# A change to a kernel

A Trainium2 kernel in Tile for eight cores. Each change is traced through the code before it is run; then its result is given, and at the end why.

## The inputs

From the reference program:

~~~python
D_MODEL = 1024
BATCH = 1
SEQ = 512
DEPTH = 1
CHUNK = 64
N_META = 16
HEAD_DIM = 64
D_MIX = D_MODEL
A_HEADS = 8
A_KV_HEADS = 2
A_GROUP = A_HEADS // A_KV_HEADS
WINDOW = 128
WINDOW_CHUNKS = WINDOW // CHUNK
B_HEADS = 8
SB_BLOCK = 128
D_FF = 2816
EPS = 1e-6
A_Q = A_HEADS * HEAD_DIM
A_KV = A_KV_HEADS * HEAD_DIM
B_W = B_HEADS * HEAD_DIM
D_IN = A_Q + 2 * A_KV + 3 * B_W
kernel_name = "hymba_swa_sink_stickbreaking_macaron"
_drawn_inputs = setup_float32
def setup_float32(seed: int = 0) -> dict:
    key = jax.random.key(0)
    ks = jax.random.split(key, 20)
    f32 = jnp.float32
    def w(k, shape, fan_in):
        return jax.random.normal(k, shape, f32) * (fan_in ** -0.5)
    def gain(k, shape):
        return 1.0 + 0.05 * jax.random.normal(k, shape, f32)
    return {
        "x": jax.random.normal(ks[0], (BATCH, SEQ, D_MODEL), f32),
        "meta_tokens": jax.random.normal(ks[1], (N_META, D_MODEL), f32),
        "ffn1_norm_g": gain(ks[2], (DEPTH, D_MODEL)),
        "ffn1_w_gate": w(ks[3], (DEPTH, D_MODEL, D_FF), D_MODEL),
        "ffn1_w_up": w(ks[4], (DEPTH, D_MODEL, D_FF), D_MODEL),
        "ffn1_w_down": w(ks[5], (DEPTH, D_FF, D_MODEL), D_FF),
        "mix_norm_g": gain(ks[6], (DEPTH, D_MODEL)),
        "w_in": w(ks[7], (DEPTH, D_MODEL, D_IN), D_MODEL),
        "q_norm_g": gain(ks[8], (DEPTH, HEAD_DIM)),
        "k_norm_g": gain(ks[9], (DEPTH, HEAD_DIM)),
        "sinks": 0.5 * jax.random.normal(ks[10], (DEPTH, A_HEADS), f32),
        "attn_out_g": gain(ks[11], (DEPTH, A_Q)),
        "sb_out_g": gain(ks[12], (DEPTH, B_W)),
        "w_o": w(ks[13], (DEPTH, D_MIX, D_MODEL), D_MIX),
        "ffn2_norm_g": gain(ks[14], (DEPTH, D_MODEL)),
        "ffn2_w_gate": w(ks[15], (DEPTH, D_MODEL, D_FF), D_MODEL),
        "ffn2_w_up": w(ks[16], (DEPTH, D_MODEL, D_FF), D_MODEL),
        "ffn2_w_down": w(ks[17], (DEPTH, D_FF, D_MODEL), D_FF),
    }
def setup_float32(seed=0):
    import zlib
    import numpy as np
    out = dict(_drawn_inputs(seed))
    spreads = {}
    factors = {'q_norm_g': 2.834, 'ffn2_norm_g': 3.951, 'sinks': 5.575}
    for name, (base, spread) in spreads.items():
        noise = np.random.default_rng([zlib.crc32(name.encode()), seed]).standard_normal(out[name].shape)
        drawn = base * np.exp(spread * noise) if base else spread * noise
        out[name] = __import__('jax').numpy.asarray(drawn.astype(out[name].dtype))
    for name, factor in factors.items():
        out[name] = (out[name] * factor).astype(out[name].dtype)
    return out
def setup_inputs():
    return {k: jnp.asarray(v).astype(jnp.bfloat16) for k, v in setup_float32(0).items()}
~~~

## The kernel

This version passes the check below. Parts that the changes do not touch are left out, as marked.

~~~python
import heapq
import ml_dtypes
import numpy as np
import concourse.bass as bass
from concourse import mybir
G = [list(range(8))]
BF = mybir.dt.bfloat16
F32 = mybir.dt.float32
AF = mybir.ActivationFunctionType
OP = mybir.AluOpType
ET = mybir.EngineType
AX = mybir.AxisListType
ALL = ("core_a", "core_b", "hbm")
EPS = 1e-6
NEG = -1e30
ZMAX = 40.0
def input_shard_spec():
    return {
        "ffn1_w_gate": (None, None, ALL),
        "ffn1_w_up": (None, None, ALL),
        "ffn1_w_down": (None, ALL, None),
        "ffn2_w_gate": (None, None, ALL),
        "ffn2_w_up": (None, None, ALL),
        "ffn2_w_down": (None, ALL, None),
        "w_o": (None, None, ALL),
        "mix_norm_g": (None, ALL),
        "sinks": (None, ALL),
    }
def _alibi_table():
    q = np.arange(128)[:, None]
    c = np.arange(128)[None, :]
    t = np.zeros((128, 320), np.float32)
    for j in range(4):
        t[:, 16 * j : 16 * j + 16] = 16 + 128 * j + q - np.arange(16)[None, :]
    t[:, 64:192] = np.where((q < 64) & (c >= 64), (q + 128) - c, 1e30)
    t[:, 192:320] = np.where((q >= 64) | (c < 64), np.abs(q - c), 1e30)
    return t
def kernel(tc, ins, outs):
    nc = tc.nc
    out = outs[0]
    NTOK = (272, 256)
    bf = ml_dtypes.bfloat16
    ident_np = np.eye(128, dtype=np.float32)
    ki, qi = np.arange(128)[:, None], np.arange(128)[None, :]
    cb = np.zeros((128, 642), np.float32)
    cb[:, 0:128] = np.where(ki >= qi, NEG, 0.0)
# ... lines 47 to 57 left out
    with (
        tc.sbuf_pool(name="sb", bufs=1) as sb,
        tc.sbuf_pool(name="wk", bufs=2) as wk,
        tc.psum_pool(name="ps", bufs=1) as ps,
    ):
        def S(shape, dt, name):
            return sb.tile(shape, dt, name=name)
        def MM(name="mm"):
            return ps.tile([128, 512], F32, name=name, tag="mm", bufs=5)
        def ST(name="st"):
            return ps.tile([128, 512], F32, name=name, tag="st", bufs=1)
        def TR(name="tr"):
            return ps.tile([128, 1024], BF, name=name, tag="tr", bufs=1)
        mm = nc.tensor.matmul
        x_sb = S([128, 4, 1024], BF, "x_sb")
        meta = S([16, 1024], BF, "meta")
        x = ins["x"][0].rearrange("(t p) d -> p t d", p=128)
        w1g, w1u = S([128, 8, 352], BF, "w1g"), S([128, 8, 352], BF, "w1u")
        w2g, w2u = S([128, 8, 352], BF, "w2g"), S([128, 8, 352], BF, "w2u")
        w1d, w2d = S([128, 3, 1024], BF, "w1d"), S([128, 3, 1024], BF, "w2d")
        w_in = S([128, 8, 6, 64], BF, "w_in")
        w_o = S([128, 8, 128], BF, "w_o")
        vec1 = S([8, 128], BF, "vec1")
        vec = S([64, 128], BF, "vec")
        I = S([128, 128], BF, "I")[:]
# ... lines 83 to 91 left out
        ss1 = [S([128, 8, 3 - h], F32, f"ss1_{h}") for h in range(2)]
        att = [S([128, 8, 256], BF, f"att{h}") for h in range(2)]
        ssa = [S([128, 8, 4], F32, f"ssa_{h}") for h in range(2)]
        h2a = [S([128, 8, 256], BF, f"h2a{h}") for h in range(2)]
        ss2 = [S([128, 8, 2], F32, f"ss2_{h}") for h in range(2)]
        rcd = [[S([128, 1024], BF, f"rcd{h}_{t}") for t in range(2)] for h in range(2)]
        fin = [[S([64, 8, 256], BF, f"fin{h}_{t}") for t in range(2)] for h in range(2)]
        h2z = [S([128, 8, 128], BF, f"h2z{h}") for h in range(2)]
        shared = [*recv, *hg, *ss1, *att, *ssa, *h2a, *ss2, *rcd[0], *rcd[1], *fin[0], *fin[1]]
        mhalf = S([128, 1], F32, "mhalf")
        eps_c = S([128, 1], F32, "eps_c")
# ... lines 103 to 106 left out
        gqk = S([128, 1], F32, "gqk")
        halfI = S([128, 128], BF, "halfI")
        xn = [S([128, 8, NTOK[h]], BF, f"xn{h}") for h in range(2)]
        act1 = [S([128, 3, NTOK[h]], BF, f"act1_{h}") for h in range(2)]
        h1T = [S([128, 256], F32, f"h1T{h}") for h in range(2)]
        qT = [S([128, 256], BF, f"qT{h}") for h in range(2)]
        kT = [S([128, NTOK[h]], BF, f"kT{h}") for h in range(2)]
        vm = S([16, 128], BF, "vm")
        vt = [S([128, 128], BF, f"vt{j}") for j in range(4)]
        act2 = [S([128, 3, 256], BF, f"act2_{h}") for h in range(2)]
        MT = [(0, 128), (128, 128), (256, 96)]
        with tc.collective(replica_groups=G, shared_outs=[t[:] for t in shared], sems=22) as cc:
            sem_i = iter(cc.sems)
            def send(dst, src, **kw):
                s = next(sem_i)
                if not isinstance(dst, bass.AP):
                    dst = dst[:]
                inc = cc.remote_dma_broadcast_einops(dst, src, remote_sem=s, **kw)
                cc.wait_inc(s, inc, acquire=[dst])
            def rs_act(dst, src, w, add=EPS):
                t = wk.tile([128, w], F32, name=f"lnr{w}")
                nc.scalar.activation(t[:], src, AF.Ln, bias=eps_c[:])
                nc.scalar.activation(dst, t[:], AF.Exp, scale=-0.5)
            def rs_pool(dst, src, w, add=EPS):
                t = wk.tile([128, w], F32, name=f"pw{w}")
                nc.vector.tensor_scalar(t[:], src, add, None, OP.add)
                nc.gpsimd.tensor_tensor(dst, t[:], mhalf[:].broadcast_to([128, w]), OP.pow)
            D = nc.sync.dma_start
            D(out=x_sb[:, 0, :], in_=x[:, 0, :])
# ... lines 136 to 142 left out
            def load_down(t, w):
                D(out=t[:, 0:2, :], in_=w[0:256, :].rearrange("(k p) f -> p k f", p=128))
                D(out=t[0:96, 2, :], in_=w[256:352, :])
            load_down(w1d, ins["ffn1_w_down"][0])
            pid = nc.sync.partition_id()
            pid_pool = nc.gpsimd.partition_id()
            D(out=cst[:], in_=d_cb[:])
            nc.vector.memset(vec[:], 1.0)
# ... lines 151 to 157 left out
            for i, o in enumerate(offs):
                D(out=w_in[:, :, i, :], in_=wi[:, :, bass.ds(o, 64)])
            D(out=slope[:], in_=d_slope[bass.ds(pid * 128, 128), :])
            D(out=sink[:], in_=ins["sinks"][:].broadcast_to([128, 1]))
            D(out=ali[:], in_=d_ali[:])
            def gate(t):
                nc.vector.memset(t, 0.0)
            def load_w2(part):
                if part == 0:
                    gate(w2g[0:1, 0:1, 0:1])
                    D(out=w2g[:], in_=ins["ffn2_w_gate"][0].rearrange("(k p) f -> p k f", p=128))
                elif part == 1:
                    gate(w2u[0:1, 0:1, 0:1])
                    D(out=w2u[:], in_=ins["ffn2_w_up"][0].rearrange("(k p) f -> p k f", p=128))
                elif part == 2:
                    gate(w_o[0:1, 0:1, 0:1])
                    gate(w_o[64:65, 0:1, 0:1])
                    wo = ins["w_o"][0]
                    D(out=w_o[0:64], in_=wo[0:512].rearrange("(r p) f -> p r f", p=64))
                    D(out=w_o[64:128], in_=wo[512:1024].rearrange("(r p) f -> p r f", p=64))
                else:
                    gate(w2d[0:1, 0:1, 0:1])
                    gate(w2d[0:1, 2:3, 0:1])
                    load_down(w2d, ins["ffn2_w_down"][0])
            dm = S([128, 512], BF, "dm")
            wps = ps.tile([128, 512], F32, name="wps")
            def warm(n, w=512):
                for _ in range(n):
                    mm(wps[:, 0:w], dm[:, 0:128], dm[:, 0:w], start=True, stop=True)
            diag = [S([128, 128], BF, f"diag{i}") for i in range(5)]
            r32 = S([128, 5], F32, "r32")
            def stat(i):
                src, n = (x_sb[:, i, :], 128) if i < 4 else (meta[:], 16)
                ss = wk.tile([128, 3], F32, name="ssx", bufs=3)
                ja = wk.tile([128, 512], BF, name="ja")
                jb = wk.tile([128, 1024], BF, name="jb")
                if i == 4:
                    nc.scalar.activation(jb[0:n], src, AF.Square, accum_out=ss[0:n, 0:1])
                    nc.vector.tensor_scalar(ss[0:n, 2:3], ss[0:n, 0:1], 1024 * EPS, None, OP.add)
                else:
                    nc.vector.tensor_tensor_reduce(ja[0:n], src[:, 0:512], src[:, 0:512], 1.0, 0.0, OP.mult, OP.add, ss[0:n, 0:1])
                    nc.scalar.activation(jb[0:n, 0:512], src[:, 512:1024], AF.Square, accum_out=ss[0:n, 1:2])
                    nc.vector.scalar_tensor_tensor(ss[0:n, 2:3], ss[0:n, 0:1], 1024 * EPS, ss[0:n, 1:2], OP.add, OP.add)
                nc.gpsimd.tensor_tensor(r32[0:n, i : i + 1], ss[0:n, 2:3], mhalf[0:n], OP.pow)
            def mkdiag(i):
                n = 128 if i < 4 else 16
                nc.vector.tensor_scalar(diag[i][0:n, 0:n], I[0:n, 0:n], r32[0:n, i : i + 1], 32.0, OP.mult, OP.mult)
            def xt(h, i, c0, plan):
                for k0, nk, dve in plan:
                    p = MM("xt")
                    for k in range(nk):
                        mm(p[:, 128 * k : 128 * k + 128], x_sb[:, i, 128 * (k0 + k) : 128 * (k0 + k + 1)], diag[i][:], start=True, stop=True)
                    if dve:
                        nc.vector.tensor_tensor(xn[h][:, k0 : k0 + nk, c0 : c0 + 128], p[:, 0 : 128 * nk].rearrange("p (k t) -> p k t", k=nk), gT1[:, k0 : k0 + nk].unsqueeze(2).broadcast_to([128, nk, 128]), OP.mult)
                    else:
                        for k in range(nk):
                            nc.scalar.activation(xn[h][:, k0 + k, c0 : c0 + 128], p[:, 128 * k : 128 * k + 128], AF.Copy, scale=gT1[:, k0 + k : k0 + k + 1])
            def xt_meta():
                p = MM("xtm")
                for k in range(8):
                    mm(p[:, 16 * k : 16 * k + 16], meta[:, 128 * k : 128 * k + 128], diag[4][0:16, 0:16], start=True, stop=True)
                nc.vector.tensor_tensor(xn[0][:, :, 0:16], p[:, 0:128].rearrange("p (k t) -> p k t", k=8), gT1[:].unsqueeze(2).broadcast_to([128, 8, 16]), OP.mult)
            def gu_tile(p, wt, xin, n, m):
                o, w = MT[m]
                for k in range(8):
                    mm(p[0:w, 0:n], wt[:, k, o : o + w], xin[:, k, :], start=(k == 0), stop=(k == 7))
            sgt = {}
            def ffn1_gu(h, kind, m):
                n, w = NTOK[h], MT[m][1]
                p = MM("gu")
                gu_tile(p, w1g if kind == "g" else w1u, xn[h], n, m)
                if kind == "g":
                    t = wk.tile([128, 272], BF, name="sg", bufs=4)
                    sgt[h, m] = t
                    nc.scalar.activation(t[0:w, 0:n], p[0:w, 0:n], AF.Silu)
                else:
                    nc.vector.tensor_tensor(act1[h][0:w, m, :], p[0:w, 0:n], sgt[h, m][0:w, 0:n], OP.mult)
            dd = {}
            def down1(h, f):
                n = NTOK[h]
                if f == 0:
                    dd[h] = sb.tile([128, 8, n], BF, name=f"d1_{h}", tag="big", bufs=2)
# ... lines 240 to 250 left out
            def reduce1(h):
                n = NTOK[h]
                p = MM("red")
                o = n - 256
                if h == 0:
                    mm(p[:, 0:16], meta_own[:], I[0:16, 0:16], start=True, stop=False)
                for t in range(2):
                    mm(p[:, o + 128 * t : o + 128 * t + 128], x_own[:, 2 * h + t, :], I, start=h == 1 and t == 0, stop=False)
                for r in range(8):
                    mm(p[:, 0:n], halfI[:], recv[h][:, r, :], start=False, stop=(r == 7))
                pj[h, "red"] = p
            def reduce_ev(h):
                n = NTOK[h]
                p = pj[h, "red"]
                pay = S([128, n], BF, f"pay1_{h}")
                sq = wk.tile([128, 272], BF, name="sq")
                pj[h, "sq"] = sq
                nc.scalar.activation(pay[:], p[:, 0:n], AF.Copy, scale=gT[:, 16:17])
                nc.scalar.activation(sq[:, 0:n], p[:, 0:n], AF.Square, scale=1 / 32)
                send(hg[h], pay[:], repeat="R p f -> S p R f")
            def reduce_keep(h):
                nc.vector.tensor_copy(h1T[h][:], pj[h, "red"][:, NTOK[h] - 256 : NTOK[h]])
            def col_sums(sq, c0s, rhs, w, name, dst):
                s = ST()
                for i, c0 in enumerate(c0s):
                    mm(s[:, w * i : w * i + w], sq[:, c0 : c0 + 128], rhs, start=True, stop=True)
                n = w * len(c0s)
                so = S([128, n], F32, name)
                nc.vector.tensor_copy(so[:], s[:, 0:n])
                send(dst, so[:], repeat="R p f -> S p R f")
            def reduce_ss(h):
                c0s = [c0 for _, c0, _ in proj_tiles(h)]
                col_sums(pj[h, "sq"], c0s, ones[:, 0:1], 1, f"so1_{h}", ss1[h])
            def sum_r(src, w):
                t = wk.tile([128, w], F32, name=f"sr{w}")
                nc.vector.tensor_reduce(t[:], src[:].rearrange("p r t -> p t r"), AX.X, OP.add)
                return t
            def proj_tiles(h):
                o = NTOK[h] - 256
                lst = [(2 * h + t, o + 128 * t, 128) for t in range(2)]
                return [(-1, 0, 16)] + lst if h == 0 else lst
            def proj_mm(h, i):
                j, c0, w = proj_tiles(h)[i]
                p = MM("pj")
                for k in range(8):
                    mm(p[0:w, 0:256], hg[h][:, k, c0 : c0 + w], w_in[:, k, 0:4, :], start=(k == 0), stop=(k == 7))
                pj[h, i] = p
            def proj_v(h, i):
                j, c0, w = proj_tiles(h)[i]
                if i == 0:
                    pj[h, "v"] = MM("pjv")
                p = pj[h, "v"]
                for k in range(8):
                    mm(p[0:w, 128 * i : 128 * i + 128], hg[h][:, k, c0 : c0 + w], w_in[:, k, 4:6, :], start=(k == 0), stop=(k == 7))
            def proj_vev(h, i):
                j, c0, w = proj_tiles(h)[i]
                dst = vm if j < 0 else vt[j]
                nc.scalar.activation(dst[:], pj[h, "v"][0:w, 128 * i : 128 * i + 128], AF.Copy, scale=pj[h, "y"][0:w, i, 1:2])
            def proj_r(h):
                nt = len(proj_tiles(h))
                ms = sum_r(ss1[h], nt)
                nc.vector.tensor_scalar(ms[:], ms[:], EPS, None, OP.add)
                pj[h, "s"] = ms
                v = wk.tile([128, 3, 4], F32, name="vn")
                nc.vector.memset(v[:], 1.0)
                nc.vector.tensor_copy(v[:, 0:nt].rearrange("p t (c a) -> p t c a", a=2)[:, :, :, 1], ms[:, 0:nt].unsqueeze(2).broadcast_to([128, nt, 2]))
                pj[h, "vn"] = v
                pj[h, "y"] = wk.tile([128, 3, 4], F32, name="yn")
            def proj_sq(h, i):
                j, c0, w = proj_tiles(h)[i]
                p = pj[h, i]
                junk = wk.tile([128, 64], BF, name="junkp")
                msq = wk.tile([128, 2], F32, name="msq", bufs=3)
                for c in range(2):
                    nc.scalar.activation(junk[0:w], p[0:w, 128 * c : 128 * c + 64], AF.Square, scale=0.125, accum_out=msq[0:w, c : c + 1])
                ms = pj[h, "s"][0:w, i : i + 1]
                v2 = pj[h, "vn"][0:w, i].rearrange("p (c a) -> p c a", a=2)
                nc.vector.scalar_tensor_tensor(v2[:, :, 0], ms.broadcast_to([w, 2]), EPS, msq[0:w], OP.mult, OP.add)
            def proj_pow(h, i0, n):
                v, y = pj[h, "vn"], pj[h, "y"]
                nc.scalar.activation(v[:, i0 : i0 + n], v[:, i0 : i0 + n], AF.Ln)
                nc.scalar.activation(y[:, i0 : i0 + n], v[:, i0 : i0 + n], AF.Exp, scale=-0.5)
            def proj_scale(h, i):
                j, c0, w = proj_tiles(h)[i]
                p, y = pj[h, i], pj[h, "y"]
                qk = wk.tile([128, 4, 64], BF, name="qk", bufs=3)
                nc.vector.tensor_tensor(qk[0:w], p[0:w, 0:256].rearrange("p (a b) -> p a b", b=64), y[0:w, i].unsqueeze(2).broadcast_to([w, 4, 64]), OP.mult)
                pj[h, "qk", i] = qk
            def proj_T(h, i):
                j, c0, w = proj_tiles(h)[i]
                if i == 0:
                    pj[h, "tr"] = TR("trq")
                    pj[h, "trk"] = ps.tile([128, 1024], BF, name="trk", tag="mm", bufs=5)
                tr, trk, qk = pj[h, "tr"], pj[h, "trk"], pj[h, "qk", i]
                o = NTOK[h] - 256
                qk2 = qk[:].rearrange("p a b -> p (a b)")
                if j >= 0:
                    nc.tensor.transpose(tr[:, c0 - o : c0 - o + 128], qk2[:, 0:128], I)
                nc.tensor.transpose(trk[:, c0 : c0 + w], qk2[0:w, 128:256], I[0:w, 0:w])
            def proj_ev(h):
                tr = pj[h, "tr"]
                nc.scalar.activation(kT[h][:], pj[h, "trk"][:, 0 : NTOK[h]], AF.Copy)
                nc.vector.tensor_scalar(qT[h][:], tr[:, 0:256], gqk[:], None, OP.mult)
            at = {}
            def key(h, b):
                if b < 0:
                    return kT[0][:, 0:16], 16, vm
                return (kT[0][:, 16 + 128 * b : 144 + 128 * b] if b < 2 else kT[1][:, 128 * (b - 2) : 128 * (b - 1)]), 128, vt[b]
            GRP = [[(1, 0), (0, 128)], [(-1, 0)]], [[(3, 0), (2, 128)], [(1, 0), (0, 256)], [(-1, 0)]]
            def gcol(h, b):
                return 128 if b == 2 * h + 1 else 0
            def b_z(h, g):
# ... lines 363 to 375 left out
                e = wk.tile([128, 512], F32, name=f"e{g}", bufs=1)
                nc.vector.tensor_scalar(e[0:n, 0:w], z[0:n, 0:w], ZMAX, None, OP.min)
                at[h, "e", g] = (e, n, w)
            def b_sp(h, g):
                e, n, w = at[h, "e", g]
                sp = wk.tile([128, 512], BF, name=f"sp{g}", bufs=1)
                nc.scalar.activation(e[0:n, 0:w], e[0:n, 0:w], AF.Exp)
                nc.scalar.activation(sp[0:n, 0:w], e[0:n, 0:w], AF.Ln, bias=1.0)
                for b, o in GRP[h][g]:
                    at[h, "sp", b] = (sp, o)
# ... lines 386 to 404 left out
            def b_dev(h, g):
                e, n, w = at[h, "e", g]
                s = at[h, "S", g]
                P = wk.tile([128, 512], F32, name="P", bufs=2)
                a = wk.tile([128, 512], BF, name=f"a{g}", bufs=1)
                nc.scalar.activation(P[0:n, 0:w], s[0:n, 0:w], AF.Exp, scale=-1.0)
                nc.vector.tensor_tensor(a[0:n, 0:w], e[0:n, 0:w], P[0:n, 0:w], OP.mult)
                for b, o in GRP[h][g]:
                    at[h, "a", b] = (a, o)
            def a_scores(h, jj):
                j = 2 * h + jj
                na = 144 if j == 0 else 272
                qa = qT[h][0:64, 128 * jj : 128 * jj + 128]
                k0, k1 = kT[0], kT[1]
                if j < 2:
                    amm = [(0, k0, 0, na)]
                elif j == 2:
                    amm = [(0, k0, 0, 16), (16, k0, 144, 128), (144, k1, 0, 128)]
                else:
                    amm = [(0, k0, 0, 16), (16, k1, 0, 256)]
                sa = MM("sa")
                for o, kt, c, w in amm:
                    mm(sa[:, o : o + w], qa, kt[0:64, c : c + w], start=True, stop=True)
                nm = wk.tile([128, 4], F32, name="nm", bufs=4)
                nc.vector.tensor_tensor_reduce(sc[j][:, 0:na], sa[:, 0:na], bias[:, j, 0:na], -1.0, sc[j][:, na : na + 1], OP.add, OP.min, nm[:, 0:1])
                at[h, "nm", jj] = nm
            def a_exp(h, jj):
                j = 2 * h + jj
                na = 144 if j == 0 else 272
                nm = at[h, "nm", jj]
                pa = wk.tile([128, 273], BF, name="pa", bufs=2)
                nc.scalar.activation(pa[:, 0 : na + 1], sc[j][:, 0 : na + 1], AF.Exp, scale=-1.0, bias=nm[:, 0:1], accum_out=nm[:, 1:2])
                at[h, "pa", jj] = pa
            def a_nrm(h, jj):
                j = 2 * h + jj
                na = 144 if j == 0 else 272
                nm, pa = at[h, "nm", jj], at[h, "pa", jj]
                nc.vector.reciprocal(nm[:, 2:3], nm[:, 1:2])
                nc.vector.tensor_scalar(pa[:, 0:na], pa[:, 0:na], nm[:, 2:3], None, OP.mult)
            def a_trans(h, jj):
                j = 2 * h + jj
                nb = 1 if j == 0 else 2
                pa = at[h, "pa", jj]
                if jj == 0:
                    at[h, "tr"] = TR("trp")
                tr = at[h, "tr"]
                b0 = 512 * jj
                for i in range(nb):
                    nc.tensor.transpose(tr[:, b0 + 128 * i : b0 + 128 * i + 128], pa[:, 16 + 128 * i : 144 + 128 * i], I)
                nc.tensor.transpose(tr[0:16, b0 + 256 : b0 + 384], pa[:, 0:16], I)
            def a_tev(h, jj):
                j = 2 * h + jj
                nb = 1 if j == 0 else 2
                tr = at[h, "tr"]
                b0 = 512 * jj
                tA = wk.tile([128, 384], BF, name="tA", bufs=2)
                nc.vector.tensor_copy(tA[:, 0 : 128 * nb], tr[:, b0 : b0 + 128 * nb])
                nc.vector.tensor_copy(tA[0:16, 256:384], tr[0:16, b0 + 256 : b0 + 384])
                at[h, "tA", jj] = tA
            def a_values(h, jj):
                if jj == 0:
                    at[h, "o"] = MM("oT")
                oT = at[h, "o"]
                j = 2 * h + jj
                nb = 1 if j == 0 else 2
                tA = at[h, "tA", jj]
                oc = slice(128 * jj, 128 * jj + 128)
                mm(oT[0:64, oc], vm[:, 0:64], tA[0:16, 256:384], start=True, stop=False)
                for i in range(nb):
                    mm(oT[0:64, oc], vt[j - nb + 1 + i][:, 0:64], tA[:, 128 * i : 128 * i + 128], start=False, stop=i == nb - 1)
            def b_values(h):
                oT = at[h, "o"]
                a, o = at[h, "a", -1]
                last = 2 * h + 1
                a0, o0 = at[h, "a", last - 1]
                mm(oT[64:128, 0:256], vt[last - 1][:, 64:128], a0[:, o0 : o0 + 256], start=True, stop=False)
                a1, o1 = at[h, "a", last]
                mm(oT[64:128, 128:256], vt[last][:, 64:128], a1[:, o1 : o1 + 128], start=False, stop=False)
                for b in range(last - 2, -1, -1):
                    a2, o2 = at[h, "a", b]
                    mm(oT[64:128, 0:256], vt[b][:, 64:128], a2[:, o2 : o2 + 256], start=False, stop=False)
                mm(oT[64:128, 0:256], vm[:, 64:128], a[0:16, o : o + 256], start=False, stop=True)
            def att_send(h):
                oT = at[h, "o"]
                pay = S([128, 256], BF, f"paya_{h}")
                sq = wk.tile([128, 272], BF, name="sq")
                nc.scalar.activation(pay[:], oT[:, 0:256], AF.Copy)
                nc.scalar.activation(sq[:, 0:256], oT[:, 0:256], AF.Square, scale=512**-0.5)
                send(att[h], pay[:], repeat="R p f -> S p R f")
                at[h, "sq"] = sq
            def att_ss(h):
                col_sums(at[h, "sq"], (0, 128), cst[:, 640:642], 2, f"soa_{h}", ssa[h])
            op = {}
            def out_mm(h):
                pA, pB = MM("pA"), MM("pB")
                for r in range(8):
                    mm(pA[:, 0:256], w_o[0:64, r, :], att[h][0:64, r, :], start=(r == 0), stop=(r == 7))
                    mm(pB[:, 0:256], w_o[64:128, r, :], att[h][64:128, r, :], start=(r == 0), stop=(r == 7))
                op[h, "p"] = pA, pB
            def out_ev(h):
                pA, pB = op[h, "p"]
                sA = wk.tile([128, 256], F32, name="sA", bufs=1)
                sB = wk.tile([128, 256], F32, name="sB", bufs=1)
                nc.vector.tensor_copy(sA[:], pA[:, 0:256])
                nc.scalar.activation(sB[:], pB[:, 0:256], AF.Copy)
                op[h, "s"] = sA, sB
            def out_r(h, rs):
                yb = wk.tile([128, 4], BF, name="yb")
                rs(yb[:], sum_r(ssa[h], 4)[:], 4)
                op[h, "yb"] = yb
            def out_rb(h):
                yb = op[h, "yb"]
                s = MM("rab")
                for c in range(2):
                    for t in range(2):
                        mm(s[:, 256 * c + 128 * t : 256 * c + 128 * t + 128], yb[:, 2 * t + c : 2 * t + c + 1].broadcast_to([128, 128]), I, start=True, stop=True)
                sA, sB = op[h, "s"]
                t1 = wk.tile([128, 256], F32, name="t1", bufs=1)
                t2 = wk.tile([128, 256], F32, name="t2", bufs=1)
                nc.vector.tensor_tensor(t1[:], sA[:], s[:, 0:256], OP.mult)
                nc.vector.tensor_tensor(t2[:], sB[:], s[:, 256:512], OP.mult)
                nc.vector.tensor_tensor(t1[:], t1[:], h1T[h][:], OP.add)
                pay = S([128, 256], BF, f"pay2_{h}")
                nc.vector.tensor_tensor(pay[:], t1[:], t2[:], OP.add)
                send(h2a[h], pay[:], repeat="R p f -> S p R f")
                op[h, "pay"] = pay
            def out_ss(h):
                sq = wk.tile([128, 272], BF, name="sq")
                nc.scalar.activation(sq[:, 0:256], op[h, "pay"][:], AF.Square, scale=1 / 32)
                op[h, "sq"] = sq
                col_sums(op[h, "sq"], (0, 128), ones[:, 0:1], 1, f"so2_{h}", ss2[h])
            f2 = {}
            def ffn2_mm(h, kind, m):
                p = MM("gu2")
                f2[h, kind, m] = p
                gu_tile(p, w2g if kind == "g" else w2u, h2a[h], 256, m)
            def ffn2_r(h, rs):
                yb = wk.tile([128, 2], BF, name="yb2")
                rs(yb[:], sum_r(ss2[h], 2)[:], 2)
                f2[h, "yb"] = yb
            def ffn2_rb(h):
                s = ST()
                for t in range(2):
                    mm(s[:, 128 * t : 128 * t + 128], f2[h, "yb"][:, t : t + 1].broadcast_to([128, 128]), I, start=True, stop=True)
                r2 = wk.tile([128, 256], BF, name="r2")
                nc.vector.tensor_copy(r2[:], s[:, 0:256])
                f2[h, "r2"] = r2
            def ffn2_g(h, m):
                w = MT[m][1]
                gr = wk.tile([128, 256], F32, name="gr", bufs=3)
                nc.vector.tensor_tensor(gr[0:w], f2[h, "g", m][0:w, 0:256], f2[h, "r2"][0:w], OP.mult)
                f2[h, "gr", m] = gr
            def ffn2_s(h, m):
                w = MT[m][1]
                t = wk.tile([128, 256], BF, name="sg2", bufs=3)
                f2[h, "sg", m] = t
                nc.scalar.activation(t[0:w], f2[h, "gr", m][0:w], AF.Silu)
                nc.vector.tensor_tensor(t[0:w], t[0:w], f2[h, "r2"][0:w], OP.mult)
            def ffn2_u(h, m):
                w = MT[m][1]
                sv = lambda ap: ap.rearrange("p (s t a) -> p s t a", t=2, a=16)
                nc.vector.tensor_tensor(
                    act2[h][0:w, m, :].rearrange("p (t s a) -> p s t a", t=2, a=16), sv(f2[h, "u", m][0:w, 0:256]), sv(f2[h, "sg", m][0:w]), OP.mult
                )
            def down2(h, t, c):
                if t == 0 and c == 0:
                    f2[h, "d"] = sb.tile([128, 2, 1024], BF, name=f"d2_{h}", tag="big", bufs=2)
                d = f2[h, "d"]
                if h == 1 and t == 1 and c == 1:
                    pp = MM("d2a"), MM("d2b")
                    for i, p in enumerate(pp):
                        for kk, (o, w) in enumerate(MT):
                            mm(p[:, 0:256], act2[h][0:w, kk, 128 * t : 128 * t + 128], w2d[0:w, kk, 512 + 256 * i : 768 + 256 * i], start=(kk == 0), stop=(kk == 2))
                    nc.vector.tensor_copy(d[:, t, 512:768], pp[0][:, 0:256])
                    nc.scalar.activation(d[:, t, 768:1024], pp[1][:, 0:256], AF.Copy)
                    send(rcd[h][t], d[:, t, :], rearrange="R (S a) f -> S (R a) f")
                    return
                p = MM("d2")
                for kk, (o, w) in enumerate(MT):
                    mm(p[:], act2[h][0:w, kk, 128 * t : 128 * t + 128], w2d[0:w, kk, 512 * c : 512 * c + 512], start=(kk == 0), stop=(kk == 2))
                if c:
                    nc.scalar.activation(d[:, t, 512 * c : 512 * c + 512], p[:], AF.Copy)
                    send(rcd[h][t], d[:, t, :], rearrange="R (S a) f -> S (R a) f")
                else:
                    nc.vector.tensor_copy(d[:, t, 512 * c : 512 * c + 512], p[:])
            def fin_own(h):
                mine = bass.ds(pid_pool * 32, 32)
                for q in range(4):
                    dst = h2z[h][:, 2 * q : 2 * q + 2, q::4].rearrange("p i (t a) -> p i t a", t=2)
                    nc.gpsimd.tensor_copy(dst, h2a[h][:, 2 * q : 2 * q + 2, mine].rearrange("p i (t a) -> p i t a", t=2))
            def fin_res(h):
                p = MM("res")
                for i in range(8):
                    mm(p[:, 128 * (i % 2) : 128 * (i % 2) + 128], h2z[h][:, i, :], I, start=i == 0, stop=i == 7)
                res = S([128, 256], F32, f"res{h}")
                nc.scalar.activation(res[:], p[:, 0:256], AF.Copy)
                f2[h, "res"] = res
                f2[h, "o"] = S([128, 256], BF, f"o{h}")
            def final(h, t):
                p = MM("fin")
                rows = slice(64 * t, 64 * t + 64)
                for q in range(4):
                    mm(p[rows, 0:256], cst[:, 384 + 64 * q : 448 + 64 * q], rcd[h][t][:, 256 * q : 256 * q + 256], start=q == 0, stop=q == 3, tile_position=(0, 64 * t))
                o = f2[h, "o"][rows]
                nc.vector.tensor_tensor(o, p[rows, 0:256], f2[h, "res"][rows], OP.add)
                send(fin[h][t], o, repeat="R p f -> S p R f")
                dst = out[0, 256 * h : 256 * h + 256, :].rearrange("(r u a) d -> u r (a d)", u=2, a=16)[t]
                nc.sync.dma_start(out=dst.rearrange("r (p c) -> p r c", c=256), in_=fin[h][t][:])
            def spread(t0, t1, fns):
                n = len(fns)
                for i, f in enumerate(fns):
                    yield t0 + (t1 - t0) * i / max(n, 1)
                    f()
            L = lambda f, *a: lambda: f(*a)
            GU0 = [("g", 0), ("g", 1), ("g", 2), ("u", 0), ("u", 1), ("u", 2)]
            GU = [("g", 0), ("u", 0), ("g", 1), ("u", 1), ("g", 2), ("u", 2)]
            rsA = rs_act
            def chain0():
# ... lines 623 to 631 left out
                mkdiag(0)
                pv = TR("pv")
                nc.tensor.transpose(pv[:, 0:8], vec1[:], I[0:8, 0:8])
                nc.vector.tensor_copy(gT1[:], pv[:, 0:8])
                mkdiag(1)
                stat(4)
                warm(2)
                xt(0, 0, 16, [(0, 4, True), (4, 4, False)])
                mkdiag(4)
                xt(0, 1, 144, [(0, 4, True)])
                xt_meta()
                xt(0, 1, 144, [(4, 2, True), (6, 2, False)])
                yield from spread(5.0, 10.8, [L(ffn1_gu, 0, *a) for a in GU0])
                yield from spread(13.7, 17.0, [L(down1, 0, f) for f in range(8)])
# ... lines 646 to 709 left out
                yield 40
                out_mm(0)
                yield 40.2
                out_r(0, rs_pool)
                out_ev(0)
                yield 42
                out_rb(0)
                yield 42.2
                out_ss(0)
                ffn2_r(0, rs_pool)
                yield 46
                ffn2_mm(0, "g", 0)
                ffn2_mm(0, "g", 1)
                yield 46.2
                ffn2_rb(0)
                ffn2_g(0, 0)
                ffn2_s(0, 0)
                yield 47
                ffn2_g(0, 1)
                ffn2_s(0, 1)
                ffn2_mm(0, "g", 2)
                yield 49.2
                ffn2_mm(0, "u", 0)
                ffn2_g(0, 2)
                ffn2_s(0, 2)
                ffn2_u(0, 0)
                ffn2_mm(0, "u", 1)
                ffn2_u(0, 1)
                yield 50.2
                ffn2_mm(0, "u", 2)
                ffn2_u(0, 2)
                fin_own(0)
                down2(0, 0, 0)
                down2(0, 0, 1)
                yield 52.1
                down2(0, 1, 0)
                down2(0, 1, 1)
                fin_res(0)
                yield 55.1
                final(0, 0)
                yield 56.1
                final(0, 1)
            def chain1():
                yield 5.5
                stat(2)
# ... lines 755 to 757 left out
                mkdiag(3)
                plan = [(0, 4, True), (4, 4, False)]
                yield 12.7
                xt(1, 2, 0, plan)
# ... lines 762 to 832 left out
                yield 46.5
                out_r(1, rs_pool)
                out_mm(1)
                yield 47.1
                out_ev(1)
                yield 49
                out_rb(1)
                yield 50.1
                out_ss(1)
                ffn2_r(1, rs_pool)
                yield 52
                ffn2_mm(1, "g", 0)
                ffn2_rb(1)
                ffn2_mm(1, "g", 1)
                ffn2_g(1, 0)
                ffn2_s(1, 0)
                ffn2_g(1, 1)
                ffn2_s(1, 1)
                yield 53
                ffn2_mm(1, "g", 2)
                ffn2_g(1, 2)
                ffn2_s(1, 2)
                ffn2_mm(1, "u", 0)
                ffn2_u(1, 0)
                yield 55.2
                ffn2_mm(1, "u", 1)
                ffn2_u(1, 1)
                yield 56
                fin_own(1)
                ffn2_mm(1, "u", 2)
                ffn2_u(1, 2)
                yield 66
                down2(1, 0, 0)
                down2(1, 0, 1)
                fin_res(1)
                down2(1, 1, 0)
                down2(1, 1, 1)
                warm(3)
                yield 69
                final(1, 0)
                warm(2)
                final(1, 1)
            def prep():
                yield 8.5
                for h in range(2):
                    nc.gpsimd.memset(h2z[h][:], 0.0)
                nc.gpsimd.tensor_copy(meta_own[:], meta[:, bass.ds(pid_pool * 128, 128)])
                nc.gpsimd.tensor_copy(x_own[:], x_sb[:, :, bass.ds(pid_pool * 128, 128)])
                yield 13.6
                nc.vector.tensor_scalar(halfI[:], I, 0.5, None, OP.mult)
                pv = TR("pv2")
                nc.tensor.transpose(pv[:, 0:64], vec[:], I[0:64, 0:64])
                nc.vector.tensor_copy(gT[:], pv[:, 0:64])
                nc.vector.scalar_tensor_tensor(gqk[:], gT[:, 17:18], 0.125, gT[:, 18:19], OP.mult, OP.mult)
                nc.vector.memset(gqk[64:128], 0.125)
                yield 18.5
                nc.vector.tensor_scalar(bias[:, :, 0:16], ali[:, 0:64].rearrange("p (j m) -> p j m", m=16), slope[:], None, OP.mult)
                nc.vector.tensor_scalar(bias[:, 0, 16:144], ali[:, 192:320], slope[:], None, OP.mult)
                for j in range(1, 4):
                    nc.vector.tensor_scalar(bias[:, j, 16:272], ali[:, 64:320], slope[:], None, OP.mult)
                for j in range(4):
                    na = 144 if j == 0 else 272
                    nc.vector.tensor_scalar(sc[j][:, na : na + 1], sink[:], -1.0, None, OP.mult)
                fold = lambda e, w, k: L(e.tensor_scalar, w[:, k, :], w[:, k, :], gT[:, 8 + k : 9 + k], None, OP.mult)
                yield from spread(22.0, 24.5, [fold(nc.vector, w2g, k) for k in range(8)])
                yield from spread(30.1, 31.2, [fold(nc.vector, w2u, k) for k in range(3, 8)])
                yield from spread(33, 36, [L(nc.gpsimd.tensor_scalar, w_o[:, k, :], w_o[:, k, :], gT[:, 32 + k : 33 + k], None, OP.mult) for k in range(8)])
                yield from spread(36, 37, [fold(nc.gpsimd, w2u, k) for k in range(3)])
            with tc.manual_schedule(engines={ET.PE, ET.Activation, ET.DVE, ET.Pool}):
                q = []
# ... lines 903 to 911 left out
~~~

## The check

Each version is built for the chip and then run in the instruction-level simulator with its race detector on. The run must end, and the outputs must be finite and agree with the reference within bounds. A version can fail by a data race, a semaphore race, a deadlock, NaN or inf, wrong values, a read of memory that it has not written, or a refusal by the build. The simulator fills memory that was never written with NaN and refuses most reads of bytes that still belong to an earlier tile. Tile gives a tile its slot at its first write; tiles of one tag take their slots in the order in which the code first writes them, while other ready work may be reordered; a deadlock over slots is found when the kernel is built.

## Change 1, to the kernel above

~~~diff
--- before.py
+++ after.py
@@ -113,7 +113,7 @@
         kT = [S([128, NTOK[h]], BF, f"kT{h}") for h in range(2)]
         vm = S([16, 128], BF, "vm")
         vt = [S([128, 128], BF, f"vt{j}") for j in range(4)]
-        act2 = [S([128, 3, 256], BF, f"act2_{h}") for h in range(2)]
+        act2 = [[S([128, 3, 128], BF, f"act2_{h}{t}") for t in range(2)] for h in range(2)]
         MT = [(0, 128), (128, 128), (256, 96)]
         with tc.collective(replica_groups=G, shared_outs=[t[:] for t in shared], sems=22) as cc:
             sem_i = iter(cc.sems)
@@ -497,35 +497,38 @@
             op = {}
             def out_mm(h):
                 pA, pB = MM("pA"), MM("pB")
-                for r in range(8):
-                    mm(pA[:, 0:256], w_o[0:64, r, :], att[h][0:64, r, :], start=(r == 0), stop=(r == 7))
-                    mm(pB[:, 0:256], w_o[64:128, r, :], att[h][64:128, r, :], start=(r == 0), stop=(r == 7))
+                for t in range(2):
+                    c = slice(128 * t, 128 * t + 128)
+                    for r in range(8):
+                        mm(pA[:, c], att[h][0:64, r, c], w_o[0:64, r, :], start=(r == 0), stop=(r == 7))
+                        mm(pB[:, c], att[h][64:128, r, c], w_o[64:128, r, :], start=(r == 0), stop=(r == 7))
                 op[h, "p"] = pA, pB
             def out_ev(h):
                 pA, pB = op[h, "p"]
-                sA = wk.tile([128, 256], F32, name="sA", bufs=1)
-                sB = wk.tile([128, 256], F32, name="sB", bufs=1)
+                sA = wk.tile([128, 256], BF, name="sA", bufs=1)
+                sB = wk.tile([128, 256], BF, name="sB", bufs=1)
                 nc.vector.tensor_copy(sA[:], pA[:, 0:256])
                 nc.scalar.activation(sB[:], pB[:, 0:256], AF.Copy)
                 op[h, "s"] = sA, sB
             def out_r(h, rs):
-                yb = wk.tile([128, 4], BF, name="yb")
-                rs(yb[:], sum_r(ssa[h], 4)[:], 4)
-                op[h, "yb"] = yb
+                y = wk.tile([128, 4], F32, name="yo")
+                rs(y[:], sum_r(ssa[h], 4)[:], 4)
+                dg = wk.tile([128, 4, 128], BF, name="dg", bufs=1)
+                for i in range(4):
+                    if i % 2:
+                        nc.scalar.activation(dg[:, i, :], I, AF.Copy, scale=y[:, i : i + 1])
+                    else:
+                        nc.vector.tensor_scalar(dg[:, i, :], I, y[:, i : i + 1], None, OP.mult)
+                op[h, "dg"] = dg
             def out_rb(h):
-                yb = op[h, "yb"]
+                dg, (sA, sB) = op[h, "dg"], op[h, "s"]
                 s = MM("rab")
-                for c in range(2):
-                    for t in range(2):
-                        mm(s[:, 256 * c + 128 * t : 256 * c + 128 * t + 128], yb[:, 2 * t + c : 2 * t + c + 1].broadcast_to([128, 128]), I, start=True, stop=True)
-                sA, sB = op[h, "s"]
-                t1 = wk.tile([128, 256], F32, name="t1", bufs=1)
-                t2 = wk.tile([128, 256], F32, name="t2", bufs=1)
-                nc.vector.tensor_tensor(t1[:], sA[:], s[:, 0:256], OP.mult)
-                nc.vector.tensor_tensor(t2[:], sB[:], s[:, 256:512], OP.mult)
-                nc.vector.tensor_tensor(t1[:], t1[:], h1T[h][:], OP.add)
+                for t in range(2):
+                    c = slice(128 * t, 128 * t + 128)
+                    mm(s[:, c], sA[:, c], dg[:, 2 * t, :], start=True, stop=False)
+                    mm(s[:, c], sB[:, c], dg[:, 2 * t + 1, :], start=False, stop=True)
                 pay = S([128, 256], BF, f"pay2_{h}")
-                nc.vector.tensor_tensor(pay[:], t1[:], t2[:], OP.add)
+                nc.vector.tensor_tensor(pay[:], s[:, 0:256], h1T[h][:], OP.add)
                 send(h2a[h], pay[:], repeat="R p f -> S p R f")
                 op[h, "pay"] = pay
             def out_ss(h):
@@ -534,64 +537,62 @@
                 op[h, "sq"] = sq
                 col_sums(op[h, "sq"], (0, 128), ones[:, 0:1], 1, f"so2_{h}", ss2[h])
             f2 = {}
-            def ffn2_mm(h, kind, m):
+            def f_mm(h, kind, t):
                 p = MM("gu2")
-                f2[h, kind, m] = p
-                gu_tile(p, w2g if kind == "g" else w2u, h2a[h], 256, m)
-            def ffn2_r(h, rs):
-                yb = wk.tile([128, 2], BF, name="yb2")
-                rs(yb[:], sum_r(ss2[h], 2)[:], 2)
-                f2[h, "yb"] = yb
-            def ffn2_rb(h):
-                s = ST()
-                for t in range(2):
-                    mm(s[:, 128 * t : 128 * t + 128], f2[h, "yb"][:, t : t + 1].broadcast_to([128, 128]), I, start=True, stop=True)
-                r2 = wk.tile([128, 256], BF, name="r2")
-                nc.vector.tensor_copy(r2[:], s[:, 0:256])
-                f2[h, "r2"] = r2
-            def ffn2_g(h, m):
-                w = MT[m][1]
-                gr = wk.tile([128, 256], F32, name="gr", bufs=3)
-                nc.vector.tensor_tensor(gr[0:w], f2[h, "g", m][0:w, 0:256], f2[h, "r2"][0:w], OP.mult)
-                f2[h, "gr", m] = gr
-            def ffn2_s(h, m):
-                w = MT[m][1]
-                t = wk.tile([128, 256], BF, name="sg2", bufs=3)
-                f2[h, "sg", m] = t
-                nc.scalar.activation(t[0:w], f2[h, "gr", m][0:w], AF.Silu)
-                nc.vector.tensor_tensor(t[0:w], t[0:w], f2[h, "r2"][0:w], OP.mult)
-            def ffn2_u(h, m):
-                w = MT[m][1]
-                sv = lambda ap: ap.rearrange("p (s t a) -> p s t a", t=2, a=16)
-                nc.vector.tensor_tensor(
-                    act2[h][0:w, m, :].rearrange("p (t s a) -> p s t a", t=2, a=16), sv(f2[h, "u", m][0:w, 0:256]), sv(f2[h, "sg", m][0:w]), OP.mult
-                )
+                f2[h, kind, t] = p
+                w = w2g if kind == "g" else w2u
+                for k in range(8):
+                    mm(p[:, 0:352], h2a[h][:, k, 128 * t : 128 * t + 128], w[:, k, :], start=(k == 0), stop=(k == 7))
+            def f_r(h, rs):
+                y = wk.tile([128, 2], F32, name="y2")
+                rs(y[:], sum_r(ss2[h], 2)[:], 2)
+                f2[h, "y"] = y
+            def f_s(h, t):
+                sg = wk.tile([128, 352], BF, name="sg2")
+                f2[h, "sg", t] = sg
+                nc.scalar.activation(sg[:], f2[h, "g", t][:, 0:352], AF.Silu, scale=f2[h, "y"][:, t : t + 1])
+            def f_a(h, t):
+                a = wk.tile([128, 352], BF, name="ac2")
+                f2[h, "a", t] = a
+                nc.vector.scalar_tensor_tensor(a[:], f2[h, "u", t][:, 0:352], f2[h, "y"][:, t : t + 1], f2[h, "sg", t][:], OP.mult, OP.mult)
+            def f_T(h, t):
+                a = f2[h, "a", t]
+                if t == 0:
+                    f2[h, "T"] = TR("trf"), ps.tile([128, 1024], BF, name="trg", tag="st", bufs=1)
+                pt, pu = f2[h, "T"]
+                for c in range(2):
+                    nc.tensor.transpose(pt[:, 256 * t + 128 * c : 256 * t + 128 * c + 128], a[:, 128 * c : 128 * c + 128], I)
+                nc.tensor.transpose(pu[0:96, 128 * t : 128 * t + 128], a[:, 256:352], I)
+                nc.vector.tensor_copy(act2[h][t][:, 0:2, :], pt[:, 256 * t : 256 * t + 256].rearrange("p (c n) -> p c n", c=2))
+                nc.scalar.activation(act2[h][t][0:96, 2, :], pu[0:96, 128 * t : 128 * t + 128], AF.Copy)
             def down2(h, t, c):
                 if t == 0 and c == 0:
                     f2[h, "d"] = sb.tile([128, 2, 1024], BF, name=f"d2_{h}", tag="big", bufs=2)
                 d = f2[h, "d"]
+                a = act2[h][t]
                 if h == 1 and t == 1 and c == 1:
                     pp = MM("d2a"), MM("d2b")
                     for i, p in enumerate(pp):
                         for kk, (o, w) in enumerate(MT):
-                            mm(p[:, 0:256], act2[h][0:w, kk, 128 * t : 128 * t + 128], w2d[0:w, kk, 512 + 256 * i : 768 + 256 * i], start=(kk == 0), stop=(kk == 2))
+                            mm(p[:, 0:256], a[0:w, kk, :], w2d[0:w, kk, 512 + 256 * i : 768 + 256 * i], start=(kk == 0), stop=(kk == 2))
                     nc.vector.tensor_copy(d[:, t, 512:768], pp[0][:, 0:256])
                     nc.scalar.activation(d[:, t, 768:1024], pp[1][:, 0:256], AF.Copy)
                     send(rcd[h][t], d[:, t, :], rearrange="R (S a) f -> S (R a) f")
                     return
                 p = MM("d2")
                 for kk, (o, w) in enumerate(MT):
-                    mm(p[:], act2[h][0:w, kk, 128 * t : 128 * t + 128], w2d[0:w, kk, 512 * c : 512 * c + 512], start=(kk == 0), stop=(kk == 2))
+                    mm(p[:], a[0:w, kk, :], w2d[0:w, kk, 512 * c : 512 * c + 512], start=(kk == 0), stop=(kk == 2))
                 if c:
                     nc.scalar.activation(d[:, t, 512 * c : 512 * c + 512], p[:], AF.Copy)
                     send(rcd[h][t], d[:, t, :], rearrange="R (S a) f -> S (R a) f")
                 else:
                     nc.vector.tensor_copy(d[:, t, 512 * c : 512 * c + 512], p[:])
             def fin_own(h):
-                mine = bass.ds(pid_pool * 32, 32)
+                mine = bass.ds(pid_pool * 16, 16)
                 for q in range(4):
                     dst = h2z[h][:, 2 * q : 2 * q + 2, q::4].rearrange("p i (t a) -> p i t a", t=2)
-                    nc.gpsimd.tensor_copy(dst, h2a[h][:, 2 * q : 2 * q + 2, mine].rearrange("p i (t a) -> p i t a", t=2))
+                    src = h2a[h][:, 2 * q : 2 * q + 2, :].rearrange("p i (t m) -> p i t m", t=2)
+                    nc.gpsimd.tensor_copy(dst, src[:, :, :, mine])
             def fin_res(h):
                 p = MM("res")
                 for i in range(8):
@@ -608,7 +609,7 @@
                 o = f2[h, "o"][rows]
                 nc.vector.tensor_tensor(o, p[rows, 0:256], f2[h, "res"][rows], OP.add)
                 send(fin[h][t], o, repeat="R p f -> S p R f")
-                dst = out[0, 256 * h : 256 * h + 256, :].rearrange("(r u a) d -> u r (a d)", u=2, a=16)[t]
+                dst = out[0, 256 * h + 128 * t : 256 * h + 128 * t + 128, :].rearrange("(r a) d -> r (a d)", a=16)
                 nc.sync.dma_start(out=dst.rearrange("r (p c) -> p r c", c=256), in_=fin[h][t][:])
             def spread(t0, t1, fns):
                 n = len(fns)
@@ -716,32 +717,26 @@
                 out_rb(0)
                 yield 42.2
                 out_ss(0)
-                ffn2_r(0, rs_pool)
+                f_r(0, rs_pool)
                 yield 46
-                ffn2_mm(0, "g", 0)
-                ffn2_mm(0, "g", 1)
+                f_mm(0, "g", 0)
+                f_mm(0, "u", 0)
                 yield 46.2
-                ffn2_rb(0)
-                ffn2_g(0, 0)
-                ffn2_s(0, 0)
+                f_s(0, 0)
+                f_a(0, 0)
                 yield 47
-                ffn2_g(0, 1)
-                ffn2_s(0, 1)
-                ffn2_mm(0, "g", 2)
+                f_mm(0, "g", 1)
+                f_s(0, 1)
                 yield 49.2
-                ffn2_mm(0, "u", 0)
-                ffn2_g(0, 2)
-                ffn2_s(0, 2)
-                ffn2_u(0, 0)
-                ffn2_mm(0, "u", 1)
-                ffn2_u(0, 1)
+                f_mm(0, "u", 1)
+                f_T(0, 0)
+                f_a(0, 1)
                 yield 50.2
-                ffn2_mm(0, "u", 2)
-                ffn2_u(0, 2)
                 fin_own(0)
                 down2(0, 0, 0)
                 down2(0, 0, 1)
                 yield 52.1
+                f_T(0, 1)
                 down2(0, 1, 0)
                 down2(0, 1, 1)
                 fin_res(0)
@@ -839,32 +834,25 @@
                 out_rb(1)
                 yield 50.1
                 out_ss(1)
-                ffn2_r(1, rs_pool)
+                f_r(1, rs_pool)
                 yield 52
-                ffn2_mm(1, "g", 0)
-                ffn2_rb(1)
-                ffn2_mm(1, "g", 1)
-                ffn2_g(1, 0)
-                ffn2_s(1, 0)
-                ffn2_g(1, 1)
-                ffn2_s(1, 1)
+                f_mm(1, "g", 0)
+                f_s(1, 0)
                 yield 53
-                ffn2_mm(1, "g", 2)
-                ffn2_g(1, 2)
-                ffn2_s(1, 2)
-                ffn2_mm(1, "u", 0)
-                ffn2_u(1, 0)
-                yield 55.2
-                ffn2_mm(1, "u", 1)
-                ffn2_u(1, 1)
-                yield 56
+                f_mm(1, "u", 0)
+                f_a(1, 0)
                 fin_own(1)
-                ffn2_mm(1, "u", 2)
-                ffn2_u(1, 2)
-                yield 66
+                yield 54
+                f_mm(1, "g", 1)
+                f_s(1, 1)
+                f_T(1, 0)
+                yield 56.2
+                f_mm(1, "u", 1)
+                f_a(1, 1)
+                fin_res(1)
                 down2(1, 0, 0)
                 down2(1, 0, 1)
-                fin_res(1)
+                f_T(1, 1)
                 down2(1, 1, 0)
                 down2(1, 1, 1)
                 warm(3)
~~~

### Trace

1. Hunks in order.
- `act2` becomes four tiles `[128, 3, 128]`, indexed `[h][t]`.
- `out_mm` swaps operands: `att` is stationary, `w_o` is moving, with halves `c` of `pA` and `pB` (tag `mm`).
- `sA`/`sB` become BF. `out_r` builds `yo` and `dg` (`bufs=1`). `out_rb` multiplies through `dg`; `t1`, `t2` and `yb` go.
- `ffn2_*` becomes `f_mm`, `f_r`, `f_s`, `f_a`, `f_T`. `f_T` uses `TR("trf")` (tag `tr`, bufs 1) and `trg` (tag `st`, bufs 1).
- `down2` reads `act2[h][t]`; `fin_own` and the `dst` of `final` change token order.
- The yield lists of both chains are rewritten.

2. `out_mm`, shapes. `att[h][0:64, r, c]` is [64, 128 tokens] and `w_o[0:64, r, :]` is [64, 128 features], so `pA[:, c]` is [token, feature]. Do the two halves spoil each other's accumulation? For t=0, r runs 0..7 with start at 0 and stop at 7; t=1 then starts in the same bank. The Trainium skill's PSUM page says a starting matmul clears the bank's written bits, not its data. The t=0 group is finished by then, so its sums stay. `pA` and `pB` are separate tiles in separate banks, so the two row halves never share one. Closed.

3. `out_r`/`out_rb`. `col_sums(..., (0, 128), cst[:, 640:642], 2, ...)` gives column 2t+c, so `dg[:, 2 * t, :]` carries the A scale and `2 * t + 1` the B scale. `sA[:, c].T @ dg` is [feature, token] with each token scaled, which matches `h1T`. Both matmuls of a half accumulate in order, and t=1 starts after t=0 stops. `pay` adds one PSUM input and one SBUF input. `yo` is written by Pool in SBUF from `pw4`, which is legal for Pool. `dg` with one slot: h=0 is read at 42 and h=1 is written at 46.5, so the slot is free.

4. `f_mm`, `f_s`, `f_a`. The output is [128, 352] fp32, 1408 bytes, inside a 2048-byte bank. `scale=y[:, t]` is per token, which is now the partition, so Silu(r·g) is right. `f_a` computes (u·r)·sg with one PSUM tensor. Every one of the 352 columns is written before it is read.

5. `down2`, `fin_own`, `final`. Old order: rank r held tokens 32r+16u+a. New: 128t+16r+a. `fin_own` takes `src[:, :, :, mine]` with mine = 16·pid..+16 in each half t, so the copy is [128, 2, 2, 16] on both sides; at pid 7 it ends at 128. `act2[h][t]` holds tokens 0..127 of half t, and `rearrange="R (S a) f"` splits 128 rows as 8×16. The output slice 256h+128t as `(r a) d` with a=16 agrees. 16·1024 = 64·256, so `(p c)` still splits. Token placement is consistent.

6. `f_T`, operands. `pt` columns are 256t+128c, up to 512 of 1024 BF. `pu[0:96, 128t..]` receives `a[:, 256:352]` transposed, [96, 128]. BF output from BF input is what a transpose writes. Rows 96..127 of chunk 2 stay unwritten, but `down2` reads `a[0:w]` with w=96 there. Closed.

7. `f_T`, lifetimes. `f2[h, "T"]` is made at t=0 and used again at t=1. So for h=0 `trf` and `trg` are first written in `f_T(0, 0)` and last read in `f_T(0, 1)`. Which other tiles of tags `tr` and `st` are first written between those two calls? The removed `ffn2_rb` took an `ST` and emptied it within the same call, so nothing was held there before.

8. Times from the printed yields. Chain0: `yield 49.2` runs `f_mm(0, "u", 1)`, `f_T(0, 0)`, `f_a(0, 1)`; `yield 50.2` runs `fin_own(0)` and two `down2`; `yield 52.1` runs `f_T(0, 1)`. Chain1: `yield 49` runs `out_rb(1)`; `yield 50.1` runs `out_ss(1)`; `yield 52` runs `f_mm(1, "g", 0)`. The merging loop is left out, but `import heapq`, `q = []` and yielded times indicate that the earliest time goes first. The sequence is then 49.2, 50.1, 50.2, 52, 52.1.

9. `out_ss(1)` at 50.1 calls `col_sums`, which does `s = ST()` and then `mm(s[:, w * i : ...])` on PE. Tag `st` has one slot:
- 49.2: `trg` for h=0 takes slot 0.
- 50.1: `s` of `so2_1` needs slot 0, still held by `trg`.
- 52.1: `f_T(0, 1)` makes the last write and read of `trg`, after which it can be released.
The first write of `s` needs that release. The release needs the `pu` transpose of `f_T(0, 1)`, a PE instruction, and the Activation read of `pu` after it.

10. Could PE run `f_T(0, 1)` before the matmul of `s`? The block is `tc.manual_schedule(engines={ET.PE, ET.Activation, ET.DVE, ET.Pool})`, which names PE, so its order is taken to be the code's. The Trainium skill says matmuls start and complete in program order, only weight loads being pulled ahead. PE therefore stands at `s` while the transposes that would free the slot are behind it. That is a cycle on one engine. If the scheduler were free to move the transposes and the Activation read of `pu` ahead, it would open; the printed `manual_schedule` argues against that.

11. Same question for tag `tr` and for h=1. `trf` for h=0 lives 49.2 to 52.1; no printed `TR` call falls inside, and `f_T(1, 0)` comes at 54. For h=1 the pair lives 54 to 56.2; chain0 there runs `final(0, 0)` at 55.1 and `final(0, 1)` at 56.1, both `MM`. Only h=0 on tag `st` clashes.

12. Tag `mm`, five slots. At 46 `g`, `u`; at 46.5 `pA`, `pB`; at 47 `g` of t=1. The first two are read out at 46.2 and `pA`, `pB` at 47.1, before `rab` at 49 and `u` at 49.2. No cycle appears there.

13. SBUF: `t1`, `t2`, `gr` and `r2` go, `sA` and `sB` halve; `dg` adds 1024 bytes and `ac2` 1408. Growth is no concern.

14. Weighing: arithmetic, token order and operand rules hold. One fault remains: the single `st` slot, held by `trg` across `out_ss(1)`. It depends on static order, not on timing, so it would be met at build, before any value is computed. The forecast is a slot deadlock; the left-out merge loop is the only reservation.

Verdict before the run: it deadlocks (chance of passing: 7 in 100).

### Result

The version deadlocked.

~~~text
concourse.bass_interp.DeadlockException: Deadlock detected!
Tile st_1221 (needed by I-1222, InstMatmult from kernel.py::276) is waiting for a slot of tag 'st' (without tag= or offset=, a tile's tag is its name) of pool 'ps' (bufs=1); all of that tag's slots are held by trg_1211.
If the tiles on a line above must be live at the same time, raise bufs= for their tag or give some of them another tag.
Core 0, ins I-1223, InstMatmult from kernel.py::276 deadlocked waiting for instruction I-1222, InstMatmult from kernel.py::276 to start in instruction I-1223
Core 0, ins I-1225, InstTensorCopy from kernel.py::279 deadlocked waiting for instruction I-1223, InstMatmult from kernel.py::276 to complete in instruction I-1225
Core 0, ins I-1225, InstTensorCopy from kernel.py::279 deadlocked waiting for instruction I-1222, InstMatmult from kernel.py::276 to complete in instruction I-1225
Core 0, ins I-1226, InstRemoteDMABroadcastHostgenTriggerAnt from kernel.py::124 deadlocked waiting for instruction I-1225, InstTensorCopy from kernel.py::279 to complete in instruction I-1226
Core 0, ins I-1227, InstRemoteWaitInc from kernel.py::125 deadlocked waiting for instruction I-1226, InstRemoteDMABroadcastHostgenTriggerAnt from kernel.py::124 to complete in instruction I-1227
Core 0, ins I-1230, InstTensorReduce from kernel.py::286 deadlocked waiting for instruction I-1227, InstRemoteWaitInc from kernel.py::125 to complete in instruction I-1230
Core 0, ins I-1230, InstTensorReduce from kernel.py::286 deadlocked waiting for instruction I-1225, InstTensorCopy from kernel.py::279 to start in instruction I-1230
Core 0, ins I-1232, InstTensorScalarPtr from kernel.py::132 deadlocked waiting for instruction I-1230, InstTensorReduce from kernel.py::286 to complete in instruction I-1232
Core 0, ins I-1233, InstTensorTensor from kernel.py::133 deadlocked waiting for instruction I-1232, InstTensorScalarPtr from kernel.py::132 to complete in instruction I-1233
[cut]
~~~

## Trying a fix

Step 9 found this fault: `st_1221` is its `s` of `so2_1`, wanted by the first `col_sums` matmul I-1222, and `trg_1211` is the h=0 tile kept from `f_T(0, 0)` for `f_T(0, 1)`. The tiles must live within one `f_T` call; `trf` has the same habit.

~~~diff
--- before.py
+++ after.py
@@ -558,7 +558,5 @@
             def f_T(h, t):
                 a = f2[h, "a", t]
-                if t == 0:
-                    f2[h, "T"] = TR("trf"), ps.tile([128, 1024], BF, name="trg", tag="st", bufs=1)
-                pt, pu = f2[h, "T"]
+                pt, pu = TR("trf"), ps.tile([128, 1024], BF, name="trg", tag="st", bufs=1)
                 for c in range(2):
                     nc.tensor.transpose(pt[:, 256 * t + 128 * c : 256 * t + 128 * c + 128], a[:, 128 * c : 128 * c + 128], I)
~~~

Each `f_T` call now writes and drains its own `trf` and `trg`, so `s` at 50.1 waits only for an earlier Activation read, and `trg` at 52.1 only for the earlier copy of `s`. No bank is added, and every column read is written in the same call. The remaining risk is a fault that the deadlock hid, in the new token order, the BF roundings or the left-out schedule; steps 2 to 5 hold for the printed lines. Chance of passing: 87 in 100.

The patched version passed the check.

The run confirms that the change passes the check once neither tile outlives an `f_T` call; it was not run on a chip. The patch cures the fault for the check and keeps the whole change. It also gives up the one `trf` shared by both calls; the message names only `trg`. "The tiles must live within one `f_T` call" is too strong: moving `f_T(0, 1)` ahead of `out_ss(1)` would also end the hold.

## Why change 1 failed

By the check's text a tile takes its slot at its first write; the one slot of a one-buffer tag returns only after every access to its holder. The waiting matmul precedes the holder's last transpose in PE order, so neither can go. Before the change, `ffn2_rb` and `col_sums` each emptied their `ST` tile within the call, so neither of these held tag `st` across another call.

On a chip. The build stops while the instructions are being ordered, so no program exists and nothing reaches a chip.

The trace in hindsight. The forecast was right. Steps 7 to 10 decided it: step 7 asked which tile of tag `st` is first written inside the pair's lifetime, step 9 named `s` of `out_ss(1)`, and step 10 closed the cycle on PE. Recounted, the numbers hold: yields 49.2, 50.1 and 52.1, one slot in `st`, five in `mm`, 1024 bytes for `dg`, 1408 for two `ac2`.

Steps 8 and 10 rested on the left-out merge loop and on `manual_schedule` keeping PE in code order; the result agrees with both. The patched version changes only `f_T` and leaves what steps 2 to 5 and step 12 treat as it was, so their closings stand in the check. It no longer holds `trf`, or half 1's `trg`, across two calls, so its pass does not test step 11, which rests on the printed yields alone. No second fault appeared.

To carry over. When a change keeps a tile of a one-slot tag alive across two calls, list by schedule time every other first write to that tag between the calls, including the other chain's; an instruction that needs the slot and is ordered ahead of an access to the holder closes a cycle, as two instructions of one engine kept in code order do here.
